# A change to a kernel

A Trainium2 kernel in Tile for eight cores. Each change is traced through the code before it is run; then its result is given, and at the end why.

## The inputs

From the reference program:

~~~python
D_MODEL = 2048
BATCH = 1
SEQ = 256
DEPTH = 1
DN_HEAD_DIM = 128
DN_HEADS = (D_MODEL // 2) // DN_HEAD_DIM
DN_WIDTH = DN_HEADS * DN_HEAD_DIM
CONV_WIDTH = 4
CHUNK = 64
POOL_WINDOWS = (2, 4, 8, 16)
POOL_GROUPS = len(POOL_WINDOWS)
POOL_WIDTH = D_MODEL - DN_WIDTH
POOL_GROUP_DIM = POOL_WIDTH // POOL_GROUPS
MIX_WIDTH = DN_WIDTH + POOL_WIDTH
IN_COLS = 4 * DN_WIDTH + 2 * DN_HEADS + POOL_WIDTH
N_EXPERTS = 16
N_GROUPS = 4
EXPERTS_PER_GROUP = N_EXPERTS // N_GROUPS
TOP_K = 2
D_EXPERT = 1024
DISPATCH_BLOCK = 128
PLE_DIM = 256
ALPHA = (2.0 * DEPTH) ** 0.25
BETA_INIT = (8.0 * DEPTH) ** -0.25
LN_EPS = 1e-5
RMS_EPS = 1e-6
kernel_name = "hybrid_deltanet_pool_groupmoe_deepnorm"
_drawn_inputs = setup_float32
def setup_float32(seed: int = 0) -> dict:
    key = jax.random.key(0)
    ks = jax.random.split(key, 24)
    f32 = jnp.float32
    nrm = lambda k, shape: jax.random.normal(k, shape, f32)
    dt = jnp.exp(jax.random.uniform(ks[5], (DEPTH, DN_HEADS), f32, math.log(1e-3), math.log(1e-1)))
    return {
        "x": nrm(ks[0], (BATCH, SEQ, D_MODEL)),
        "p": nrm(ks[1], (DEPTH, BATCH, SEQ, PLE_DIM)),
        "w_in": nrm(ks[2], (DEPTH, D_MODEL, IN_COLS)) * D_MODEL ** -0.5,
        "conv_w": nrm(ks[3], (DEPTH, CONV_WIDTH, 3 * DN_WIDTH)) * CONV_WIDTH ** -0.5,
        "a_log": jnp.log(jax.random.uniform(ks[4], (DEPTH, DN_HEADS), f32, 1.0, 16.0)),
        "dt_bias": dt + jnp.log(-jnp.expm1(-dt)),
        "dn_norm_w": 1.0 + 0.02 * nrm(ks[6], (DEPTH, DN_HEAD_DIM)),
        "pool_w": nrm(ks[7], (DEPTH, POOL_GROUPS, POOL_GROUP_DIM, POOL_GROUP_DIM)) * POOL_GROUP_DIM ** -0.5,
        "pool_scale": 1.0 + 0.1 * nrm(ks[8], (DEPTH, POOL_WIDTH)),
        "w_out": nrm(ks[9], (DEPTH, MIX_WIDTH, D_MODEL)) * (MIX_WIDTH ** -0.5 * BETA_INIT),
        "ln1_g": 1.0 + 0.02 * nrm(ks[10], (DEPTH, D_MODEL)),
        "ln1_b": 0.02 * nrm(ks[11], (DEPTH, D_MODEL)),
        "w_router": nrm(ks[12], (D_MODEL, N_EXPERTS)) * D_MODEL ** -0.5,
        "b_router": 0.01 * nrm(ks[13], (N_EXPERTS,)),
        "w_e_gate": nrm(ks[14], (DEPTH, N_EXPERTS, D_MODEL, D_EXPERT)) * D_MODEL ** -0.5,
        "w_e_up": nrm(ks[15], (DEPTH, N_EXPERTS, D_MODEL, D_EXPERT)) * D_MODEL ** -0.5,
        "w_e_down": nrm(ks[16], (DEPTH, N_EXPERTS, D_EXPERT, D_MODEL)) * (D_EXPERT ** -0.5 * BETA_INIT),
        "ln2_g": 1.0 + 0.02 * nrm(ks[17], (DEPTH, D_MODEL)),
        "ln2_b": 0.02 * nrm(ks[18], (DEPTH, D_MODEL)),
        "w_ple_proj": nrm(ks[19], (DEPTH, PLE_DIM, D_MODEL)) * (PLE_DIM ** -0.5 * BETA_INIT),
        "w_ple_gate": nrm(ks[20], (DEPTH, D_MODEL, D_MODEL)) * D_MODEL ** -0.5,
    }
def setup_float32(seed=0):
    import zlib
    import numpy as np
    out = dict(_drawn_inputs(seed))
    spreads = {}
    factors = {'dn_norm_w': 3.555, 'ln2_g': 2.948, 'ln2_b': 2.963}
    for name, (base, spread) in spreads.items():
        noise = np.random.default_rng([zlib.crc32(name.encode()), seed]).standard_normal(out[name].shape)
        drawn = base * np.exp(spread * noise) if base else spread * noise
        out[name] = __import__('jax').numpy.asarray(drawn.astype(out[name].dtype))
    for name, factor in factors.items():
        out[name] = (out[name] * factor).astype(out[name].dtype)
    return out
def setup_inputs():
    return {k: jnp.asarray(v).astype(jnp.bfloat16) for k, v in setup_float32(0).items()}
~~~

## The kernel

This version passes the check below. Parts that the changes do not touch are left out, as marked.

~~~python
import math
import ml_dtypes
import numpy as np
import concourse.bass as bass
import concourse.tile as tile
from concourse import mybir
from concourse.kernels.custom_comms.mesh import tile_mesh_allgather_device
BF = mybir.dt.bfloat16
F32 = mybir.dt.float32
F16 = mybir.dt.float16
I32 = mybir.dt.int32
ALU = mybir.AluOpType
ACT = mybir.ActivationFunctionType
AX = mybir.AxisListType
GROUP = [list(range(8))]
ALPHA = 2.0 ** 0.25
CORES = ("core_a", "core_b", "hbm")
WIN = 64
RING = 14
DEPTH = 4
DBG = None
def input_shard_spec():
# ... lines 23 to 55 left out
def kernel(tc, ins, outs):
# ... lines 57 to 61 left out
    SYNC = mybir.DependencyInfo(mybir.DependencyClass.Sync, mybir.DependencyReason.DATA)
    chain = []
    def wload(o, i):
        ins_ = nc.sync.dma_start(out=o, in_=i)
        if len(chain) >= DEPTH:
            tc.add_manual_dep(ins_.ins, chain[-DEPTH].ins.name, SYNC, reason="limit queued loads")
        chain.append(ins_)
        return ins_
    def dbg(name, ap):
        if DBG is not None:
            DBG(nc, name, ap)
    V, S, G, T = nc.vector, nc.scalar, nc.gpsimd, nc.tensor
    streams = iter(range(100))
    def allgather(o, i, pat):
        tile_mesh_allgather_device(tc, o, i, pat, replica_groups=GROUP, stream=next(streams))
    cpool_cm = tc.sbuf_pool(name="const", bufs=1)
    wpool_cm = tc.sbuf_pool(name="gu", bufs=1)
    ppool_cm = tc.psum_pool(name="psum", bufs=1)
    with cpool_cm as cp, wpool_cm as wp, ppool_cm as pp:
        def psum(name, shape=(128, 512), dt=F32):
            return pp.tile(list(shape), dt, name=name, tag="ps", bufs=4)
        def ctile(shape, dt, name, tag=None):
            return cp.tile(list(shape), dt, name=name, tag=tag or name)
        apool_cm = tc.sbuf_pool(name="pa", bufs=1)
        with apool_cm as ap_:
            def at(shape, dt, name, tag=None, bufs=1):
                return ap_.tile(list(shape), dt, name=name, tag=tag or name, bufs=bufs)
            ms_cm = tc.manual_schedule(engines={mybir.EngineType.PE})
            ms_cm.__enter__()
            wz = ctile([128, 512], BF, "wz")
            V.memset(wz[:], 0.0)
            S.preload_act_table_set("natural_log_exp_and_others")
            x = ctile([128, 2, 2048], BF, "x", "x8")
            xv = ins["x"][0].rearrange("(h p) d -> p h d", p=128)
            cb = ctile([128, 8, 128], BF, "cb")
            nc.scalar.dma_start(out=cb[:, 0:2].rearrange("p a b -> p (a b)"), in_=cb_d[:, 0:256])
            for q in range(4):
# ... lines 99 to 105 left out
            def load_head(t):
                for q in range(2):
                    wload(wq4[t][:, 8 * q:8 * q + 8], w_in[:, 8 * q:8 * q + 8, bass.ds(pid * 128 + t * 1024, 128)])
# ... lines 109 to 145 left out
            V.tensor_scalar(out=mneg[:], in0=uincl, scalar1=-1.0, scalar2=1e30, op0=ALU.add, op1=ALU.mult)
            eps6 = ctile([128, 4], F32, "eps6")
            V.memset(eps6[:, 0:1], 1e-6)
            V.memset(eps6[:, 1:2], math.log(128.0 ** -0.5))
            V.memset(eps6[:, 2:3], 1e-5)
            gu_ps = []
            for i in range(4):
                t_ = pp.tile([128, 2, 256], F32, name=f"gu_ps{i}")
                gu_ps.append(t_)
            wos = [at([128, 8, 256], BF, f"wo{w}", tag=f"wq{w}") for w in range(2)]
            wov = ins["w_out"][0].rearrange("(w r p) c -> p w r c", w=2, p=128)
            wload(wos[1][:], wov[:, 1])
            wload(wos[0][:], wov[:, 0])
            xs_ = at([128, 2, 256], BF, "xs_")
            wload(xs_[:], xv[:, :, bass.ds(pid * 256, 256)])
            lnrows = at([8, 4, 256], BF, "lnrows")
            for k, nm in enumerate(("ln1_g", "ln1_b", "ln2_g", "ln2_b")):
                nc.gpsimd.dma_start(out=lnrows[:, k, :], in_=ins[nm][0].rearrange("(r c) -> r c", r=8))
            wr = at([128, 16, 16], BF, "wr")
            nc.gpsimd.dma_start(out=wr[:], in_=ins["w_router"].rearrange("(p j) e -> p j e", j=16))
            ln1p = at([128, 2, 16], BF, "ln1p")
            nc.gpsimd.dma_start(out=ln1p[:, 0], in_=ins["ln1_g"][0].rearrange("(p j) -> p j", j=16))
            nc.gpsimd.dma_start(out=ln1p[:, 1], in_=ins["ln1_b"][0].rearrange("(p j) -> p j", j=16))
            wrs = at([128, 2, 16], BF, "wrs")
            nc.gpsimd.dma_start(out=wrs[:], in_=ins["w_router"][bass.ds(pid * 256, 256), :].rearrange("(k p) e -> p k e", p=128))
            brb = at([128, 16], BF, "brb")
            nc.gpsimd.dma_start(out=brb[:], in_=ins["b_router"].rearrange("(a e) -> a e", a=1).to_broadcast([128, 16]))
            g1s = at([128, 2], BF, "g1s")
            nc.gpsimd.dma_start(out=g1s[:], in_=ins["ln1_g"][0, bass.ds(pid * 256, 256)].rearrange("(k p) -> p k", p=128))
            g2s = at([128, 2], BF, "g2s")
            nc.gpsimd.dma_start(out=g2s[:], in_=ins["ln2_g"][0, bass.ds(pid * 256, 256)].rearrange("(k p) -> p k", p=128))
            lnsl = ctile([128, 4, 256], BF, "lnsl")
            for k, nm in enumerate(("ln1_g", "ln1_b", "ln2_g", "ln2_b")):
                nc.gpsimd.dma_start(out=lnsl[:, k, :], in_=ins[nm][:, bass.ds(pid * 256, 256)].to_broadcast([128, 256]))
            pb_ = at([128, 2, 256], BF, "pb_")
            wload(pb_[:], ins["p"][0, 0].rearrange("(h p) k -> p h k", p=128))
            wpp = at([128, 2, 256], BF, "wpp")
            wload(wpp[:], ins["w_ple_proj"][0].rearrange("(k p) c -> p k c", p=128))
            guw = []
            def load_gu(e):
                t_ = wp.tile([128, 2, 16, 128], BF, name=f"guw{e}", tag="guw", bufs=RING)
                for k, nm in enumerate(("w_e_gate", "w_e_up")):
                    for q in range(2):
                        wload(t_[:, k, 8 * q:8 * q + 8].rearrange("p (j t) c -> p j t c", t=2),
                              ins[nm][0, e].rearrange("(j p t) c -> p j t c", j=8, t=2)[:, 4 * q:4 * q + 4])
                guw.append(t_)
            for e in range(RING):
                load_gu(e)
            def warm(n, bank=2):
                for i in range(n):
                    T.matmul(gu_ps[(bank + i) % 4 if n == 8 else bank][:].rearrange("p a b -> p (a b)"), lhsT=wz[:, 0:128], rhs=wz[:], start=True, stop=True)
            warm(8, 0)
            xT = at([128, 8, 2, 256], BF, "xT")
            for j in range(8):
                pt = psum("xt_ps", (128, 2, 2, 128), BF)
                for t in range(2):
                    for h in range(2):
                        T.transpose(pt[:, t, h, :], x[:, h, j * 256 + t * 128:j * 256 + (t + 1) * 128], ident)
                (V.tensor_copy if j % 2 == 0 else S.copy)(out=xT[:, j].rearrange("p t n -> p (t n)"), in_=pt[:].rearrange("p t h n -> p (t h n)"))
            pcw = psum("pcw", (128, 3, 4), BF)
            for t in range(3):
                T.transpose(pcw[:, t, :], cw4[:, t, :], ident[0:4, 0:4])
            cwT = at([128, 12], F32, "cwT")
            V.tensor_copy(out=cwT[:], in_=pcw[:].rearrange("p a b -> p (a b)"))
# ... lines 210 to 216 left out
            PJ = [gu_ps[3][:, 0], gu_ps[0][:, 0], gu_ps[1][:, 0], gu_ps[0][:, 1]]
            PU = [gu_ps[2][:, 0], gu_ps[3][:, 1]]
            def projmm(t, c):
                mm(PJ[t], wq4[t][:, c, :], xT[:, c // 2, c % 2, :], c == 0, c == 15)
            def sigmoid(i, nm, shape=(128, 256)):
                s_ = at(list(shape), F32, nm)
                S.activation(out=s_[:], in_=i, func=ACT.Exp, scale=-1.0)
                S.activation(out=s_[:], in_=s_[:], func=ACT.Ln, bias=1.0)
                S.activation(out=s_[:], in_=s_[:], func=ACT.Exp, scale=-1.0)
                return s_
            CV = {}
            def conv(t):
                y = at([128, 256], F32, f"cv{t}")
                S.mul(out=y[:], in_=PJ[t], mul=cwT[:, 4 * t + 3:4 * t + 4])
                for d in (1, 2, 3):
                    V.scalar_tensor_tensor(out=y[:, d:256], in0=PJ[t][:, 0:256 - d], scalar=cwT[:, 4 * t + 3 - d:4 * t + 4 - d], in1=y[:, d:256], op0=ALU.mult, op1=ALU.add)
                CV[t] = (y, sigmoid(y[:], f"sg{t}"))
            def l2a(t):
                conv(t)
                y, sg = CV[t]
                V.tensor_mul(out=y[:], in0=y[:], in1=sg[:])
                sq = at([128, 256], BF, f"sq{t}")
                V.tensor_mul(out=sq[:], in0=y[:], in1=y[:])
                CV[t] = (y, sg, sq)
            def l2b(t, o):
                y, sg, sq = CV[t]
                pss = psum("pss", (128, 256))
                mm(pss[:], ones_b[:], sq[:], True, True)
                S.activation(out=sg[:], in_=pss[:], func=ACT.Ln, bias=eps6[:, 0:1])
                if t == 0:
                    S.activation(out=sg[:], in_=sg[:], func=ACT.Exp, scale=-0.5, bias=eps6[:, 1:2])
                else:
                    S.activation(out=sg[:], in_=sg[:], func=ACT.Exp, scale=-0.5)
                V.tensor_mul(out=o, in0=y[:], in1=sg[:])
# ... lines 251 to 262 left out
            F = []
            def fill(n):
                for _ in range(min(n, len(F))):
                    F.pop(0)()
            def f_v():
                conv(2)
                V.tensor_mul(out=vT[:], in0=CV[2][0][:], in1=CV[2][1][:])
            def f_q():
                l2b(0, qT)
                V.tensor_mul(out=qd1[:], in0=qT[:, 128:256], in1=egB[:])
            def f_aq():
                paq = psum("paq", (128, 2, 128))
                for h in range(2):
                    mm(paq[:, h], kT[:, h * 128:(h + 1) * 128], qT[:, h * 128:(h + 1) * 128], True, True)
                V.tensor_mul(out=aq[:], in0=paq[:], in1=dec[:])
            def umm(h, c):
                mm(PU[h], xT[:, c // 2, c % 2, h * 128:(h + 1) * 128], wu[:, c, :], c == 0, c == 15)
                if c == 15:
                    S.copy(out=u[:, h], in_=PU[h])
            def f_tk():
                ptk = psum("ptk", (128, 4, 128), F16)
                for h in range(2):
                    T.transpose(ptk[:, h], kT[:, h * 128:(h + 1) * 128], id16[:])
                    T.transpose(ptk[:, 2 + h], vT[:, h * 128:(h + 1) * 128], id16[:])
                V.tensor_scalar(out=kdec0[:], in0=ptk[:, 0], scalar1=dec[:, 0, 127:128], scalar2=None, op0=ALU.mult)
                V.tensor_copy(out=vt[:], in_=ptk[:, 2:4])
            def f_z():
                sgz = sigmoid(PJ[3], "sgz")
                V.scalar_tensor_tensor(out=zs[:], in0=PJ[3], scalar=nwf[:, 0:1], in1=sgz[:], op0=ALU.mult, op1=ALU.mult)
            def f_pd():
                pd = psum("pd", (128, 2, 256))
                for k in range(2):
                    mm(pd[:, k, :], u[:, 0, k * 128:(k + 1) * 128], mtab[:, 0, :], True, False)
                    mm(pd[:, k, 128:256], u[:, 1, k * 128:(k + 1) * 128], mtab[:, 1, 128:256], False, True)
                S.copy(out=dT[:], in_=pd[:])
            def f_yp():
                pyp = psum("pyp", (128, 256))
                for k in range(2):
                    mm(pyp[:], pw[:, k], dT[:, k], k == 0, k == 1)
                V.tensor_scalar(out=y1[:, 1], in0=pyp[:], scalar1=nwf[:, 1:2], scalar2=None, op0=ALU.mult)
                allgather(evp[:], y1[:, 1], "R p f -> S p R f")
            def later(f, *args):
                F.append(lambda: f(*args))
# ... lines 306 to 372 left out
            BT = at([128, 2, 128], BF, "BT")
            for h in range(2):
                V.scalar_tensor_tensor(out=BT[:, h], in0=pkk[:, h], scalar=beta[:, h:h + 1], in1=dec[:, h], op0=ALU.mult, op1=ALU.mult)
            def evac(h, o, i):
                if h == 0:
                    V.tensor_copy(out=o, in_=i)
                else:
                    S.copy(out=o, in_=i)
# ... lines 381 to 392 left out
            X, XT = [None, None], [None, None]
# ... lines 394 to 495 left out
            def mixT(w, ev, k):
                for R in range(8):
                    T.matmul(pmT[:, k], lhsT=wos[w][:, R, k * 128:(k + 1) * 128], rhs=ev[:, R, :], start=w == 1 and R == 0 and k == 0, stop=w == 0 and R == 7, skip_group_check=True)
            def mix(w, ev, h):
                for R in range(8):
                    T.matmul(pm[:, h], lhsT=ev[:, R, h * 128:(h + 1) * 128], rhs=wos[w][:, R, :], start=w == 1 and R == 0 and h == 0, stop=w == 0 and R == 7, skip_group_check=True)
# ... lines 502 to 549 left out
            with tc.issue_after(e2done.ins):
                plg = psum("plg", (128, 2, 2, 8), BF)
                for k in range(2):
                    for t in range(2):
                        T.transpose(plg[:, k, t, :], lnrows[:, k, t::2], ident[0:8, 0:8])
                gb1 = ctile([128, 2, 2, 8], F32, "gb1")
                V.tensor_copy(out=gb1[:], in_=plg[:])
                pl2 = psum("pl2", (128, 2, 2, 8), BF)
                for m in range(2):
                    for k in range(2):
                        T.transpose(pl2[:, m, k, :], lnrows[:, 2 + m, k * 128:(k + 1) * 128], ident[0:8, 0:8])
                gb2 = ctile([128, 2, 8, 2], BF, "gb2")
                V.tensor_copy(out=gb2[:].rearrange("p k r m -> p m k r"), in_=pl2[:])
                g2f = ctile([128, 2], F32, "g2f")
                V.tensor_copy(out=g2f[:], in_=g2s[:])
                ppT = psum("ppT", (128, 2, 2, 128), BF)
                for h in range(2):
                    for k in range(2):
                        T.transpose(ppT[:, k, h], pb_[:, h, k * 128:(k + 1) * 128], ident)
                pT = at([128, 2, 256], BF, "pT")
                S.copy(out=pT[:], in_=ppT[:].rearrange("p k h n -> p k (h n)"))
                hp = ctile([128, 2, 256], F32, "hp")
                for h in range(2):
                    ppp = psum("ppp", (128, 256))
                    for k in range(2):
                        mm(ppp[:], pT[:, k, h * 128:(h + 1) * 128], wpp[:, k], k == 0, k == 1)
                    S.mul(out=hp[:, h], in_=ppp[:], mul=0.5)
                hpb = ctile([128, 2, 256], F32, "hpb")
                io = ctile([128, 512], F16, "io")
                G.iota(io[:], [[1, 512]], base=0, channel_multiplier=0, allow_small_or_imprecise_dtypes=True)
                tm = ctile([128, 2, 16], F32, "tm")
                ti = ctile([128, 32], F32, "ti")
                G.iota(ti[:], [[0, 2], [1, 16]], base=0, channel_multiplier=0, allow_small_or_imprecise_dtypes=True)
                tiv = ti[:].rearrange("p (h e) -> p h e", h=2)
                V.tensor_scalar(out=tm[:], in0=tiv, scalar1=-(2.0 ** -21), scalar2=1.0, op0=ALU.mult, op1=ALU.add)
                pat = ctile([128, 32], F32, "pat")
                V.tensor_scalar(out=pat[:], in0=ti[:], scalar1=0.5, scalar2=None, op0=ALU.is_gt)
            warm(10, 3)
        bpool_cm = tc.sbuf_pool(name="pb", bufs=1, reuse_waits="tile")
        dpool_cm = tc.sbuf_pool(name="pdn", bufs=1, reuse_waits="tile")
        with dpool_cm as dp:
          hall = dp.tile([128, 9, 512], BF, name="hall")
          hidT = dp.tile([128, 768], BF, name="hidT")
          CwT = dp.tile([128, 4, 256], BF, name="CwT")
          ax1 = dp.tile([128, 2, 256], F32, name="ax1")
          axT = dp.tile([128, 2, 256], F32, name="axT")
          with bpool_cm as bp:
            def bt(shape, dt, name):
                return bp.tile(list(shape), dt, name=name)
# ... lines 599 to 677 left out
            mm(ppos[:, 2], ones_b[:], scn[:, 1], False, True)
            warm(5)
            pk = bt([128, 2, 2], F32, "pk")
            jk = bt([128, 2, 16], F32, "jk")
            P = bt([128, 2, 512], BF, "P")
            P1 = bt([128, 2, 512], BF, "P1")
            for h in range(2):
                for i, kk in enumerate((k1f, k2f)):
                    V.scalar_tensor_tensor(out=jk[:, h], in0=kk[:, h], scalar=1.0, in1=ppos[:, h], op0=ALU.mult, op1=ALU.mult, accum_out=pk[:, i, h:h + 1])
            for h in range(2):
                V.tensor_scalar(out=P1[:, h], in0=io[:], scalar1=pk[:, 0, h:h + 1], scalar2=None, op0=ALU.is_equal)
                lastP = V.scalar_tensor_tensor(out=P[:, h], in0=io[:], scalar=pk[:, 1, h:h + 1], in1=P1[:, h], op0=ALU.is_equal, op1=ALU.add)
            cnt = bt([128, 3, 16], I32, "cnt")
            with tc.issue_after(lastP.ins):
                V.tensor_copy(out=cnt[:, 0:2], in_=ppos[:, 2:4])
                V.tensor_reduce(out=cnt[:, 2, 0:8], in_=ppos[:, 3].rearrange("p (a b) -> p a b", b=2), axis=AX.X, op=ALU.max)
            xg = bt([128, 17 * 512], BF, "xg")
            V.memset(xg[:, 8192:8704], 0.0)
            xgv = xg[:, 0:8192].rearrange("p (r t n) -> p r t n", t=2, n=512)
            pxgs = {}
            def disp(i, h):
                R, t = i // 2, i % 2
                if h == 0:
                    pxgs[i] = psum("pxg")
                mm(pxgs[i][:], ns[h][R // 2][:, (R % 2) * 256 + t:(R % 2 + 1) * 256:2], P[:, h], h == 0, h == 1)
                if h == 0:
                    return
                if t == 0:
                    V.tensor_scalar(out=xgv[:, R, t, :], in0=pxgs[i][:], scalar1=gb1[:, 0, t, R:R + 1], scalar2=gb1[:, 1, t, R:R + 1], op0=ALU.mult, op1=ALU.add)
                else:
                    S.activation(out=xgv[:, R, t, :], in_=pxgs[i][:], func=ACT.Identity, scale=gb1[:, 0, t, R:R + 1], bias=gb1[:, 1, t, R:R + 1])
            for i in range(3):
# ... lines 710 to 715 left out
            tc.keep_in_program_order(S.preload_act_table_set("silu_and_others"))
            dbg("xg", xgv)
            _, st_pe = nc.values_load_multi_w_load_instructions(cnt[0:1, 0, :], [mybir.EngineType.PE], min_val=0, max_val=512, skip_runtime_bounds_check_because="an expert's first row is a sum of counts, at most 512")
            _, nn_pe = nc.values_load_multi_w_load_instructions(cnt[0:1, 2, 0:8], [mybir.EngineType.PE], min_val=0, max_val=256, skip_runtime_bounds_check_because="an expert has at most 256 tokens")
            _, st_v = nc.values_load_multi_w_load_instructions(cnt[0:1, 0, :], [mybir.EngineType.DVE], min_val=0, max_val=512, skip_runtime_bounds_check_because="an expert's first row is a sum of counts, at most 512")
            _, st_a = nc.values_load_multi_w_load_instructions(cnt[0:1, 0, :], [mybir.EngineType.Activation], min_val=0, max_val=512, skip_runtime_bounds_check_because="an expert's first row is a sum of counts, at most 512")
            gsem = tc.alloc_semaphore("gsem")
            xes = {}
            def window(e):
                xe = bp.tile([128, 2, 16, WIN], BF, name="xe", bufs=2)
                for q in range(2):
                    w_ = V.tensor_copy(out=xe[:, q], in_=xg[:, bass.ds(st_v[e + q], 8192)].rearrange("p (c n) -> p c n", n=512)[:, :, 0:WIN])
                    xes.setdefault("first", w_)
                xes[e] = xe
            window(0)
            firstx = xes["first"]
            with tc.issue_after(firstx.ins):
                V.memset(hall[:, 8, :], 0.0)
                for h in range(2):
                    V.tensor_tensor(out=hpb[:, h], in0=hp[:, h], in1=lnsl[:, 3], op=ALU.add)
            for e in range(0, 16, 2):
                for k in range(2):
                    if e + k >= RING:
                        load_gu(e + k)
                if e + 2 < 16:
                    window(e + 2)
                xe = xes[e]
                gus = [gu_ps[(e + q) % 4] for q in range(2)]
                with tc.tile_critical(done={(gsem, 1): [wz, *gus, guw[e], guw[e + 1], xe]}):
                    with T.If(nn_pe[e // 2] > WIN):
                        def over(c, first, lastc):
                            for q in range(2):
                                for k in range(2):
                                    if c is None:
                                        l_, r_ = wz[:, 0:128], wz[:, 0:256 - WIN]
                                    else:
                                        l_ = guw[e + q][:, k].rearrange("p c n -> p (c n)")[:, bass.ds(c * 128, 128)]
                                        r_ = xg[:, bass.ds(st_pe[e + q] + c * 512 + WIN, 256 - WIN)]
                                    mm(gus[q][:, k, WIN:256], l_, r_, first, lastc)
                        over(None, True, False)
                        with T.Fori(0, 16) as c:
                            over(c, False, False)
                        over(None, False, True)
                    for q in range(2):
                        for k in range(2):
                            for c in range(16):
                                last = mm(gus[q][:, k, 0:WIN], guw[e + q][:, k, c, :], xe[:, q, c, :], c == 0, c == 15)
                    last.then_inc(gsem, 1)
                for q in range(2):
                    h1 = bp.tile([128, 256], F32, name="h1", bufs=2)
                    S.activation(out=h1[:], in_=gus[q][:, 0], func=ACT.Silu)
                    V.tensor_tensor(out=hidT[:, bass.ds(st_v[e + q], 256)], in0=h1[:], in1=gus[q][:, 1], op=ALU.mult)
            with tc.issue_after(firstx.ins):
                wsum = bt([128, 2], F32, "wsum")
                wk = bt([128, 2, 2], F32, "wk")
                for i, kk in enumerate((k1f, k2f)):
                    V.tensor_tensor(out=jk[:], in0=kk, in1=ex[:], op=ALU.mult)
                    V.tensor_reduce(out=wk[:, i], in_=jk[:], axis=AX.X, op=ALU.add)
                V.tensor_tensor(out=wsum[:], in0=wk[:, 0], in1=wk[:, 1], op=ALU.add)
                V.reciprocal(out=wsum[:], in_=wsum[:])
                V.tensor_tensor(out=wk[:], in0=wk[:], in1=wsum[:].unsqueeze(1).to_broadcast([128, 2, 2]), op=ALU.mult)
                wd_ = bt([128, 2], F32, "wd_")
                V.tensor_tensor(out=wd_[:], in0=wk[:, 0], in1=wk[:, 1], op=ALU.subtract)
# ... lines 779 to 786 left out
                for h in range(2):
                    V.tensor_scalar(out=ax1[:, h], in0=r32[:, h], scalar1=rstd[:, h:h + 1], scalar2=nmr[:, h:h + 1], op0=ALU.mult, op1=ALU.add)
                    V.scalar_tensor_tensor(out=ax1[:, h], in0=ax1[:, h], scalar=ALPHA, in1=lnsl[:, 0], op0=ALU.mult, op1=ALU.mult)
                    V.scalar_tensor_tensor(out=ax1[:, h], in0=lnsl[:, 1], scalar=ALPHA, in1=ax1[:, h], op0=ALU.mult, op1=ALU.add)
                    pxt = psum("pxt", (128, 2, 128))
                    for k in range(2):
                        T.transpose(pxt[:, k], ax1[:, h, k * 128:(k + 1) * 128], identf[:])
                    V.tensor_copy(out=axT[:, :, h * 128:(h + 1) * 128], in_=pxt[:])
                for k in range(2):
                    V.tensor_scalar(out=axT[:, k], in0=axT[:, k], scalar1=g2f[:, k:k + 1], scalar2=None, op0=ALU.mult)
          epool_cm = tc.sbuf_pool(name="pe", bufs=1, reuse_waits="tile")
          with epool_cm as ep:
            def et(shape, dt, name):
                return ep.tile(list(shape), dt, name=name)
            wds = []
            for e in range(0, 16, 2):
                t_ = wp.tile([128, 2, 8, 256], BF, name=f"wd{e}", tag="guw", bufs=RING)
                for k in range(2):
                    for q in range(2):
                        wload(t_[:, k, 4 * q:4 * q + 4], ins["w_e_down"][0, e + k].rearrange("(r p) c -> p r c", p=128)[:, 4 * q:4 * q + 4])
                wds.append(t_)
            allgather(hall[:, 0:8, :], hidT[:, 0:512], "R p f -> S p R f")
            YT = [et([128, 768], BF, f"YT{k}") for k in range(2)]
            dsem = tc.alloc_semaphore("dsem")
            wg = wp.tile([128, 8, 2, 256], BF, name="wg", tag="guw", bufs=RING)
            wgv = ins["w_ple_gate"][0].rearrange("(r k p) c -> p r k c", r=8, k=2)
            wload(wg[:, 0:4], wgv[:, 0:4])
            wload(wg[:, 4:8], wgv[:, 4:8])
            warm(20)
            ms_cm.__exit__(None, None, None)
            ms2 = tc.manual_schedule(engines={mybir.EngineType.PE, mybir.EngineType.DVE, mybir.EngineType.Activation})
            ms2.__enter__()
            mh = et([128, 2], F32, "mh")
            V.memset(mh[:, 0:1], -0.5)
            V.memset(mh[:, 1:2], 0.5)
            hes = []
            hf = hall[:].rearrange("p r n -> p (r n)")
            def hwin(e):
                he = ep.tile([128, 2, 8, WIN], BF, name=f"he{e}")
                for q in range(2):
                    V.tensor_copy(out=he[:, q], in_=hf[:, bass.ds(st_v[e + q], 4096)].rearrange("p (r n) -> p r n", n=512)[:, :, 0:WIN])
                hes.append(he)
            hwin(0)
            hwin(2)
            for e in range(0, 16, 2):
                wdt = wds[e // 2]
                if e > 8:
                    for i in range(2):
                        T.matmul(gu_ps[e % 4][:].rearrange("p a b -> p (a b)"), lhsT=wz[:, 0:128], rhs=wz[:], start=True, stop=True)
                yps = [gu_ps[(e + q) % 4] for q in range(2)]
                if e + 4 < 16:
                    hwin(e + 4)
                he = hes[e // 2]
                with tc.tile_critical(done={(dsem, 1): [wz, *yps, wdt, he]}):
                    with T.If(nn_pe[e // 2] > WIN):
                        def over2(c, first, lastc):
                            for q in range(2):
                                for k in range(2):
                                    if c is None:
                                        l_, r_ = wz[:, 0:128], wz[:, 0:256 - WIN]
                                    else:
                                        l_ = wdt[:, q].rearrange("p r c -> p (r c)")[:, bass.ds(c * 256 + k * 128, 128)]
                                        r_ = hf[:, bass.ds(st_pe[e + q] + c * 512 + WIN, 256 - WIN)]
                                    mm(yps[q][:, k, WIN:256], l_, r_, first, lastc)
                        over2(None, True, False)
                        with T.Fori(0, 8) as c:
                            over2(c, False, False)
                        over2(None, False, True)
                    for q in range(2):
                        for k in range(2):
                            for R in range(8):
                                last = mm(yps[q][:, k, 0:WIN], wdt[:, q, R, k * 128:(k + 1) * 128], he[:, q, R, :], R == 0, R == 7)
                    last.then_inc(dsem, 1)
                for q in range(2):
                    V.tensor_copy(out=YT[0][:, bass.ds(st_v[e + q], 256)], in_=yps[q][:, 0])
                    S.copy(out=YT[1][:, bass.ds(st_a[e + q], 256)], in_=yps[q][:, 1])
            Y = et([128, 4, 256], BF, "Y")
            warm(4, 0)
            for g in range(2):
                py_ = psum("py_", (128, 2, 2, 128), BF)
                for q in range(2):
                    for k in range(2):
                        T.transpose(py_[:, q, k], YT[k][:, (2 * g + q) * 128:(2 * g + q + 1) * 128], ident)
                (V.tensor_copy if g == 0 else S.copy)(out=Y[:, 2 * g:2 * g + 2], in_=py_[:].rearrange("p q k c -> p q (k c)"))
            r2 = et([128, 2, 256], F32, "r2")
            jk2 = et([128, 256], F32, "jk2")
            ev4 = []
            warm(2, 1)
            for h in range(2):
                hs = slice(h * 128, (h + 1) * 128)
                e4i = et([128, 130], F32, f"e4i{h}")
                e4b = e4i[:, 0:128].bitcast(BF)
                pr2 = psum("pr2", (128, 256))
# ... lines 880 to 887 left out
                for k in range(2):
                    V.scalar_tensor_tensor(out=e4b[:, k * 128:(k + 1) * 128], in0=prt2[:, k], scalar=g2f[:, k:k + 1], in1=axT[:, k, hs], op0=ALU.mult, op1=ALU.add)
                ev = et([128, 8, 130], F32, f"ev4{h}")
                allgather(ev[:], e4i[:], "R p f -> S p R f")
                ev4.append(ev)
            dbg("r2", r2[:])
            ov = out[0].rearrange("(h p) (r c) -> p r h c", p=128, r=8)
            r2g = et([128, 2, 256], F32, "r2g")
            for h in range(2):
                V.tensor_tensor(out=r2g[:, h], in0=r2[:, h], in1=lnsl[:, 2], op=ALU.mult)
            pgw2 = psum("pgw2", (2, 256))
            for R in range(8):
                for k in range(2):
                    mm(pgw2[:], gb2[:, k, R, :], wg[:, R, k, :], R == 0 and k == 0, R == 7 and k == 1)
            gw = et([2, 256], F32, "gw")
            S.copy(out=gw[:], in_=pgw2[:])
            ms = [et([128, 2], F32, f"ms{h}") for h in range(2)]
            va2 = [et([128, 2], F32, f"va2{h}") for h in range(2)]
            rs2 = [et([128, 2], F32, f"rs2{h}") for h in range(2)]
            msT = [et([2, 128], F32, f"msT{h}") for h in range(2)]
            x2 = et([128, 2, 256], F32, "x2")
            lo = et([128, 2, 256], F32, "lo")
            pg = [psum("pg", (128, 256)) for h in range(2)]
            def stat(h):
                sm2 = et([128, 2], F32, f"sm2{h}")
                V.tensor_reduce(out=sm2[:], in_=ev4[h][:, :, 128:130].rearrange("p r f -> p f r"), axis=AX.X, op=ALU.add)
                V.tensor_scalar(out=ms[h][:, 0:1], in0=sm2[:, 0:1], scalar1=-1.0 / 2048, scalar2=None, op0=ALU.mult)
                V.tensor_scalar(out=va2[h][:, 0:1], in0=sm2[:, 1:2], scalar1=1.0 / 2048, scalar2=None, op0=ALU.mult)
                V.scalar_tensor_tensor(out=va2[h][:, 1:2], in0=ms[h][:, 0:1], scalar=ms[h][:, 0:1], in1=va2[h][:, 0:1], op0=ALU.mult, op1=ALU.min)
                V.tensor_scalar(out=va2[h][:, 0:1], in0=va2[h][:, 0:1], scalar1=va2[h][:, 1:2], scalar2=1e-5, op0=ALU.subtract, op1=ALU.add)
                G.tensor_tensor(out=rs2[h][:, 0:1], in0=va2[h][:, 0:1], in1=mh[:, 0:1], op=ALU.pow)
            def stat2(h):
                V.tensor_mul(out=ms[h][:, 1:2], in0=va2[h][:, 0:1], in1=rs2[h][:, 0:1])
                V.tensor_scalar(out=rs2[h][:, 1:2], in0=rs2[h][:, 0:1], scalar1=0.5, scalar2=None, op0=ALU.mult)
            def gate(h, Rs):
                for R in Rs:
                    for k in range(2):
                        mm(pg[h][:], ev4[h][:, R, k * 64:(k + 1) * 64].bitcast(BF), wg[:, R, k, :], R == 0 and k == 0, False)
            def msrow(h):
                pms = psum("pms", (2, 128))
                T.transpose(pms[:], ms[h][:], identf[:])
                S.copy(out=msT[h][:], in_=pms[:])
            def close(h):
                mm(pg[h][:], msT[h][:], gw[:], False, True)
                S.activation(out=lo[:, h], in_=pg[h][:], func=ACT.Tanh, scale=rs2[h][:, 1:2])
            def normed(h):
                V.scalar_tensor_tensor(out=x2[:, h], in0=lnsl[:, 2], scalar=ms[h][:, 0:1], in1=r2g[:, h], op0=ALU.mult, op1=ALU.add)
                V.scalar_tensor_tensor(out=x2[:, h], in0=x2[:, h], scalar=rs2[h][:, 0:1], in1=hpb[:, h], op0=ALU.mult, op1=ALU.add)
            def store(h):
                V.tensor_mul(out=lo[:, h], in0=lo[:, h], in1=hp[:, h])
                e5i = et([128, 256], BF, f"e5i{h}")
                V.tensor_tensor(out=e5i[:], in0=lo[:, h], in1=x2[:, h], op=ALU.add)
                ev5 = et([128, 8, 256], BF, f"ev5{h}")
                allgather(ev5[:], e5i[:], "R p f -> S p R f")
                nc.sync.dma_start(out=ov[:, :, h, :], in_=ev5[:])
# ... lines 943 to 959 left out
~~~

## The check

Each version is built for the chip and then run in the instruction-level simulator with its race detector on. The run must end, and the outputs must be finite and agree with the reference within bounds. A version can fail by a data race, a semaphore race, a deadlock, NaN or inf, wrong values, a read of memory that it has not written, or a refusal by the build. The simulator fills memory that was never written with NaN and refuses most reads of bytes that still belong to an earlier tile. Tile gives a tile its slot at its first write; tiles of one tag take their slots in the order in which the code first writes them, while other ready work may be reordered; a deadlock over slots is found when the kernel is built.

## Change 1, to the kernel above

~~~diff
--- before.py
+++ after.py
@@ -78,8 +78,20 @@
     wpool_cm = tc.sbuf_pool(name="gu", bufs=1)
     ppool_cm = tc.psum_pool(name="psum", bufs=1)
     with cpool_cm as cp, wpool_cm as wp, ppool_cm as pp:
+        psb = [pp.tile([128, 2, 256], F32, name=f"psb{i}") for i in range(4)]
+        turn = [0]
+        def bank():
+            turn[0] += 1
+            return psb[turn[0] % 4]
         def psum(name, shape=(128, 512), dt=F32):
-            return pp.tile(list(shape), dt, name=name, tag="ps", bufs=4)
+            v = bank()[:].rearrange("p a b -> p (a b)")
+            if dt != F32:
+                v = v.bitcast(dt)
+            v = v[0:shape[0], 0:math.prod(shape[1:])]
+            names = "abcd"[:len(shape) - 1]
+            if len(names) > 1:
+                v = v.rearrange(f"p ({' '.join(names)}) -> p {' '.join(names)}", **dict(zip(names, shape[1:])))
+            return v
         def ctile(shape, dt, name, tag=None):
             return cp.tile(list(shape), dt, name=name, tag=tag or name)
         apool_cm = tc.sbuf_pool(name="pa", bufs=1)
@@ -157,7 +169,6 @@
             wload(wos[1][:], wov[:, 1])
             wload(wos[0][:], wov[:, 0])
             xs_ = at([128, 2, 256], BF, "xs_")
-            wload(xs_[:], xv[:, :, bass.ds(pid * 256, 256)])
             lnrows = at([8, 4, 256], BF, "lnrows")
             for k, nm in enumerate(("ln1_g", "ln1_b", "ln2_g", "ln2_b")):
                 nc.gpsimd.dma_start(out=lnrows[:, k, :], in_=ins[nm][0].rearrange("(r c) -> r c", r=8))
@@ -175,12 +186,8 @@
             g2s = at([128, 2], BF, "g2s")
             nc.gpsimd.dma_start(out=g2s[:], in_=ins["ln2_g"][0, bass.ds(pid * 256, 256)].rearrange("(k p) -> p k", p=128))
             lnsl = ctile([128, 4, 256], BF, "lnsl")
-            for k, nm in enumerate(("ln1_g", "ln1_b", "ln2_g", "ln2_b")):
+            for k, nm in enumerate(("ln1_g", "ln1_b")):
                 nc.gpsimd.dma_start(out=lnsl[:, k, :], in_=ins[nm][:, bass.ds(pid * 256, 256)].to_broadcast([128, 256]))
-            pb_ = at([128, 2, 256], BF, "pb_")
-            wload(pb_[:], ins["p"][0, 0].rearrange("(h p) k -> p h k", p=128))
-            wpp = at([128, 2, 256], BF, "wpp")
-            wload(wpp[:], ins["w_ple_proj"][0].rearrange("(k p) c -> p k c", p=128))
             guw = []
             def load_gu(e):
                 t_ = wp.tile([128, 2, 16, 128], BF, name=f"guw{e}", tag="guw", bufs=RING)
@@ -195,6 +202,7 @@
                 for i in range(n):
                     T.matmul(gu_ps[(bank + i) % 4 if n == 8 else bank][:].rearrange("p a b -> p (a b)"), lhsT=wz[:, 0:128], rhs=wz[:], start=True, stop=True)
             warm(8, 0)
+            G.tensor_copy(out=xs_[:], in_=x[:, :, bass.ds(pid * 256, 256)])
             xT = at([128, 8, 2, 256], BF, "xT")
             for j in range(8):
                 pt = psum("xt_ps", (128, 2, 2, 128), BF)
@@ -562,19 +570,6 @@
                 V.tensor_copy(out=gb2[:].rearrange("p k r m -> p m k r"), in_=pl2[:])
                 g2f = ctile([128, 2], F32, "g2f")
                 V.tensor_copy(out=g2f[:], in_=g2s[:])
-                ppT = psum("ppT", (128, 2, 2, 128), BF)
-                for h in range(2):
-                    for k in range(2):
-                        T.transpose(ppT[:, k, h], pb_[:, h, k * 128:(k + 1) * 128], ident)
-                pT = at([128, 2, 256], BF, "pT")
-                S.copy(out=pT[:], in_=ppT[:].rearrange("p k h n -> p k (h n)"))
-                hp = ctile([128, 2, 256], F32, "hp")
-                for h in range(2):
-                    ppp = psum("ppp", (128, 256))
-                    for k in range(2):
-                        mm(ppp[:], pT[:, k, h * 128:(h + 1) * 128], wpp[:, k], k == 0, k == 1)
-                    S.mul(out=hp[:, h], in_=ppp[:], mul=0.5)
-                hpb = ctile([128, 2, 256], F32, "hpb")
                 io = ctile([128, 512], F16, "io")
                 G.iota(io[:], [[1, 512]], base=0, channel_multiplier=0, allow_small_or_imprecise_dtypes=True)
                 tm = ctile([128, 2, 16], F32, "tm")
@@ -690,7 +685,9 @@
             cnt = bt([128, 3, 16], I32, "cnt")
             with tc.issue_after(lastP.ins):
                 V.tensor_copy(out=cnt[:, 0:2], in_=ppos[:, 2:4])
-                V.tensor_reduce(out=cnt[:, 2, 0:8], in_=ppos[:, 3].rearrange("p (a b) -> p a b", b=2), axis=AX.X, op=ALU.max)
+                V.tensor_reduce(out=cnt[:, 2, 0:1], in_=ppos[:, 3, 0:2], axis=AX.X, op=ALU.max)
+                V.tensor_reduce(out=cnt[:, 2, 1:4], in_=ppos[:, 3, 2:14].rearrange("p (a b) -> p a b", b=4), axis=AX.X, op=ALU.max)
+                V.tensor_reduce(out=cnt[:, 2, 4:5], in_=ppos[:, 3, 14:16], axis=AX.X, op=ALU.max)
             xg = bt([128, 17 * 512], BF, "xg")
             V.memset(xg[:, 8192:8704], 0.0)
             xgv = xg[:, 0:8192].rearrange("p (r t n) -> p r t n", t=2, n=512)
@@ -716,35 +713,35 @@
             tc.keep_in_program_order(S.preload_act_table_set("silu_and_others"))
             dbg("xg", xgv)
             _, st_pe = nc.values_load_multi_w_load_instructions(cnt[0:1, 0, :], [mybir.EngineType.PE], min_val=0, max_val=512, skip_runtime_bounds_check_because="an expert's first row is a sum of counts, at most 512")
-            _, nn_pe = nc.values_load_multi_w_load_instructions(cnt[0:1, 2, 0:8], [mybir.EngineType.PE], min_val=0, max_val=256, skip_runtime_bounds_check_because="an expert has at most 256 tokens")
+            _, nn_pe = nc.values_load_multi_w_load_instructions(cnt[0:1, 2, 0:5], [mybir.EngineType.PE], min_val=0, max_val=256, skip_runtime_bounds_check_because="an expert has at most 256 tokens")
             _, st_v = nc.values_load_multi_w_load_instructions(cnt[0:1, 0, :], [mybir.EngineType.DVE], min_val=0, max_val=512, skip_runtime_bounds_check_because="an expert's first row is a sum of counts, at most 512")
             _, st_a = nc.values_load_multi_w_load_instructions(cnt[0:1, 0, :], [mybir.EngineType.Activation], min_val=0, max_val=512, skip_runtime_bounds_check_because="an expert's first row is a sum of counts, at most 512")
             gsem = tc.alloc_semaphore("gsem")
             xes = {}
-            def window(e):
-                xe = bp.tile([128, 2, 16, WIN], BF, name="xe", bufs=2)
-                for q in range(2):
+            SECS = [(0, 2), (2, 4), (6, 4), (10, 4), (14, 2)]
+            def window(i):
+                e, m = SECS[i]
+                xe = bp.tile([128, 4, 16, WIN], BF, name="xe", bufs=2)
+                for q in range(m):
                     w_ = V.tensor_copy(out=xe[:, q], in_=xg[:, bass.ds(st_v[e + q], 8192)].rearrange("p (c n) -> p c n", n=512)[:, :, 0:WIN])
                     xes.setdefault("first", w_)
-                xes[e] = xe
+                xes[i] = xe
             window(0)
             firstx = xes["first"]
             with tc.issue_after(firstx.ins):
                 V.memset(hall[:, 8, :], 0.0)
-                for h in range(2):
-                    V.tensor_tensor(out=hpb[:, h], in0=hp[:, h], in1=lnsl[:, 3], op=ALU.add)
-            for e in range(0, 16, 2):
-                for k in range(2):
+            for i, (e, m) in enumerate(SECS):
+                for k in range(m):
                     if e + k >= RING:
                         load_gu(e + k)
-                if e + 2 < 16:
-                    window(e + 2)
-                xe = xes[e]
-                gus = [gu_ps[(e + q) % 4] for q in range(2)]
-                with tc.tile_critical(done={(gsem, 1): [wz, *gus, guw[e], guw[e + 1], xe]}):
-                    with T.If(nn_pe[e // 2] > WIN):
+                if i + 1 < len(SECS):
+                    window(i + 1)
+                xe = xes[i]
+                gus = gu_ps[0:m] if i % 2 == 0 else [bank() for q in range(m)]
+                with tc.tile_critical(done={(gsem, 1): [wz, *gus, *guw[e:e + m], xe, xg]}):
+                    with T.If(nn_pe[i] > WIN):
                         def over(c, first, lastc):
-                            for q in range(2):
+                            for q in range(m):
                                 for k in range(2):
                                     if c is None:
                                         l_, r_ = wz[:, 0:128], wz[:, 0:256 - WIN]
@@ -756,12 +753,12 @@
                         with T.Fori(0, 16) as c:
                             over(c, False, False)
                         over(None, False, True)
-                    for q in range(2):
+                    for q in range(m):
                         for k in range(2):
                             for c in range(16):
                                 last = mm(gus[q][:, k, 0:WIN], guw[e + q][:, k, c, :], xe[:, q, c, :], c == 0, c == 15)
                     last.then_inc(gsem, 1)
-                for q in range(2):
+                for q in range(m):
                     h1 = bp.tile([128, 256], F32, name="h1", bufs=2)
                     S.activation(out=h1[:], in_=gus[q][:, 0], func=ACT.Silu)
                     V.tensor_tensor(out=hidT[:, bass.ds(st_v[e + q], 256)], in0=h1[:], in1=gus[q][:, 1], op=ALU.mult)
@@ -798,20 +795,26 @@
           with epool_cm as ep:
             def et(shape, dt, name):
                 return ep.tile(list(shape), dt, name=name)
-            wds = []
-            for e in range(0, 16, 2):
-                t_ = wp.tile([128, 2, 8, 256], BF, name=f"wd{e}", tag="guw", bufs=RING)
-                for k in range(2):
+            wds = {}
+            for e, m in [(i, 2) for i in range(0, 14, 2)] + [(14, 1), (15, 1)]:
+                t_ = wp.tile([128, m, 8, 256], BF, name=f"wd{e}", tag="guw", bufs=RING)
+                for k in range(m):
                     for q in range(2):
                         wload(t_[:, k, 4 * q:4 * q + 4], ins["w_e_down"][0, e + k].rearrange("(r p) c -> p r c", p=128)[:, 4 * q:4 * q + 4])
-                wds.append(t_)
+                    wds[e + k] = (t_, k)
             allgather(hall[:, 0:8, :], hidT[:, 0:512], "R p f -> S p R f")
             YT = [et([128, 768], BF, f"YT{k}") for k in range(2)]
             dsem = tc.alloc_semaphore("dsem")
+            pb_ = et([128, 2, 256], BF, "pb_")
+            wload(pb_[:], ins["p"][0, 0].rearrange("(h p) k -> p h k", p=128))
+            wpp = et([128, 2, 256], BF, "wpp")
+            wload(wpp[:], ins["w_ple_proj"][0].rearrange("(k p) c -> p k c", p=128))
             wg = wp.tile([128, 8, 2, 256], BF, name="wg", tag="guw", bufs=RING)
             wgv = ins["w_ple_gate"][0].rearrange("(r k p) c -> p r k c", r=8, k=2)
             wload(wg[:, 0:4], wgv[:, 0:4])
             wload(wg[:, 4:8], wgv[:, 4:8])
+            for k, nm in enumerate(("ln2_g", "ln2_b")):
+                wload(lnsl[:, 2 + k, :], ins[nm][:, bass.ds(pid * 256, 256)].to_broadcast([128, 256]))
             warm(20)
             ms_cm.__exit__(None, None, None)
             ms2 = tc.manual_schedule(engines={mybir.EngineType.PE, mybir.EngineType.DVE, mybir.EngineType.Activation})
@@ -821,47 +824,63 @@
             V.memset(mh[:, 1:2], 0.5)
             hes = []
             hf = hall[:].rearrange("p r n -> p (r n)")
-            def hwin(e):
-                he = ep.tile([128, 2, 8, WIN], BF, name=f"he{e}")
-                for q in range(2):
+            DSECS = [(0, 2, 0), (2, 4, 1), (6, 4, 2), (10, 2, 3), (12, 2, 3), (14, 1, 4), (15, 1, 4)]
+            def hwin(i):
+                if i >= len(DSECS):
+                    return
+                e, m, _ = DSECS[i]
+                he = ep.tile([128, m, 8, WIN], BF, name=f"he{e}")
+                for q in range(m):
                     V.tensor_copy(out=he[:, q], in_=hf[:, bass.ds(st_v[e + q], 4096)].rearrange("p (r n) -> p r n", n=512)[:, :, 0:WIN])
                 hes.append(he)
             hwin(0)
-            hwin(2)
-            for e in range(0, 16, 2):
-                wdt = wds[e // 2]
-                if e > 8:
-                    for i in range(2):
-                        T.matmul(gu_ps[e % 4][:].rearrange("p a b -> p (a b)"), lhsT=wz[:, 0:128], rhs=wz[:], start=True, stop=True)
-                yps = [gu_ps[(e + q) % 4] for q in range(2)]
-                if e + 4 < 16:
-                    hwin(e + 4)
-                he = hes[e // 2]
-                with tc.tile_critical(done={(dsem, 1): [wz, *yps, wdt, he]}):
-                    with T.If(nn_pe[e // 2] > WIN):
+            hwin(1)
+            for i, (e, m, c_) in enumerate(DSECS):
+                nb = (m + 1) // 2
+                if i in (1, 3, 4):
+                    bk = [bank() for _ in range(2 * nb)]
+                elif i == 6:
+                    bk = gu_ps[2:4]
+                else:
+                    bk = gu_ps[0:2 * nb]
+                yv = lambda q, k: bk[k * nb + q // 2][:, q % 2]
+                if i > 2:
+                    for _ in range(2 if m > 1 else 1):
+                        T.matmul(bk[0][:].rearrange("p a b -> p (a b)"), lhsT=wz[:, 0:128], rhs=wz[:], start=True, stop=True)
+                hwin(i + 2)
+                he = hes[i]
+                wt = lambda q: wds[e + q][0][:, wds[e + q][1]]
+                tl = list({id(wds[e + q][0]): wds[e + q][0] for q in range(m)}.values())
+                with tc.tile_critical(done={(dsem, 1): [wz, *bk, *tl, he, hall]}):
+                    with T.If(nn_pe[c_] > WIN):
                         def over2(c, first, lastc):
-                            for q in range(2):
+                            for q in range(m):
                                 for k in range(2):
                                     if c is None:
                                         l_, r_ = wz[:, 0:128], wz[:, 0:256 - WIN]
                                     else:
-                                        l_ = wdt[:, q].rearrange("p r c -> p (r c)")[:, bass.ds(c * 256 + k * 128, 128)]
+                                        l_ = wt(q).rearrange("p r c -> p (r c)")[:, bass.ds(c * 256 + k * 128, 128)]
                                         r_ = hf[:, bass.ds(st_pe[e + q] + c * 512 + WIN, 256 - WIN)]
-                                    mm(yps[q][:, k, WIN:256], l_, r_, first, lastc)
+                                    mm(yv(q, k)[:, WIN:256], l_, r_, first, lastc)
                         over2(None, True, False)
                         with T.Fori(0, 8) as c:
                             over2(c, False, False)
                         over2(None, False, True)
-                    for q in range(2):
+                    for q in range(m):
                         for k in range(2):
                             for R in range(8):
-                                last = mm(yps[q][:, k, 0:WIN], wdt[:, q, R, k * 128:(k + 1) * 128], he[:, q, R, :], R == 0, R == 7)
+                                last = mm(yv(q, k)[:, 0:WIN], wt(q)[:, R, k * 128:(k + 1) * 128], he[:, q, R, :], R == 0, R == 7)
                     last.then_inc(dsem, 1)
-                for q in range(2):
-                    V.tensor_copy(out=YT[0][:, bass.ds(st_v[e + q], 256)], in_=yps[q][:, 0])
-                    S.copy(out=YT[1][:, bass.ds(st_a[e + q], 256)], in_=yps[q][:, 1])
+                for q in range(m):
+                    V.tensor_copy(out=YT[0][:, bass.ds(st_v[e + q], 256)], in_=yv(q, 0))
+                    S.copy(out=YT[1][:, bass.ds(st_a[e + q], 256)], in_=yv(q, 1))
+            ppT = psum("ppT", (128, 2, 2, 128), BF)
+            for h in range(2):
+                for k in range(2):
+                    T.transpose(ppT[:, k, h], pb_[:, h, k * 128:(k + 1) * 128], ident)
+            pT = et([128, 2, 256], BF, "pT")
+            S.copy(out=pT[:], in_=ppT[:].rearrange("p k h n -> p k (h n)"))
             Y = et([128, 4, 256], BF, "Y")
-            warm(4, 0)
             for g in range(2):
                 py_ = psum("py_", (128, 2, 2, 128), BF)
                 for q in range(2):
@@ -871,7 +890,12 @@
             r2 = et([128, 2, 256], F32, "r2")
             jk2 = et([128, 256], F32, "jk2")
             ev4 = []
-            warm(2, 1)
+            hp = et([128, 2, 256], F32, "hp")
+            ppp = gu_ps[1]
+            for h in range(2):
+                for k in range(2):
+                    mm(ppp[:, h], pT[:, k, h * 128:(h + 1) * 128], wpp[:, k], k == 0, k == 1)
+            S.mul(out=hp[:], in_=ppp[:], mul=0.5)
             for h in range(2):
                 hs = slice(h * 128, (h + 1) * 128)
                 e4i = et([128, 130], F32, f"e4i{h}")
@@ -895,6 +919,9 @@
             r2g = et([128, 2, 256], F32, "r2g")
             for h in range(2):
                 V.tensor_tensor(out=r2g[:, h], in0=r2[:, h], in1=lnsl[:, 2], op=ALU.mult)
+            hpb = et([128, 2, 256], F32, "hpb")
+            for h in range(2):
+                V.tensor_tensor(out=hpb[:, h], in0=hp[:, h], in1=lnsl[:, 3], op=ALU.add)
             pgw2 = psum("pgw2", (2, 256))
             for R in range(8):
                 for k in range(2):
~~~

### Trace

1. The diff, hunk by hunk.
   - `psum()` no longer takes tag "ps" with 4 slots. It returns views of four fixed tiles `psb0..3`, in turn.
   - The `xs_` load becomes `G.tensor_copy` from `x`.
   - `lnsl[:, 2:4]`, `pb_`, `wpp`, `pT`, `hp` and `hpb` move to the pool "pe" or late loads, and the `ppT` transposes move behind the down pass.
   - `cnt[:, 2, 0:8]` becomes five maxima, and `nn_pe` gets five registers.
   - Gate/up runs in sections of 2,4,4,4,2 experts, on `gu_ps` or `psb`. `xe` doubles, and the critical's list gains `xg`.
   - `wd` for 14 and 15 are separate tiles.
   - The down pass has seven sections, with two experts sharing a bank.
   - `warm(4, 0)` and `warm(2, 1)` go. `ppp` uses `gu_ps[1]`.

2. PSUM space. `psb` is [128,2,256] F32, 2 KiB or one bank each: 4 banks. `gu_ps` is 4 more. The total is 8, which is what a partition has.

3. View legality. `psum("pxg")` has one name, so no rearrange. `(128,2,2,128)` BF: the bitcast gives 1024 columns, the slice 512, and the rearrange `p (a b c)` fits. `(2,256)` slices two partitions. `ptk` F16 takes 512 of 1024. The passing code already bitcasts an AP to BF (`e4b`) and indexes it. Every use printed indexes or rearranges, which a view allows.

4. Can rotation overwrite a live value? Formerly a fifth tile waited for any free slot; now call n+4 lands on call n's bank whatever is live. Tile still orders each write after reads that precede it in program order, so only a read written after call n+4 is in danger. `f_aq`, `f_tk`, `f_pd`, `f_yp`, `l2b`, `xt_ps`, `plg` and `pl2` each consume before the next four calls. `ppos` is last read by the `cnt` ops, before the first `pxg`. At the tail: `pgw2` on turn t, `pg` on t+1 and t+2, `pms` on t+3 and t+4. The second `pms` returns to `pgw2`'s bank, whose `S.copy` into `gw` is earlier in program order; both `pg` keep theirs. `pkk`, `pm`, `pmT` and the `disp` loop's order sit in left-out lines and are not decided here.

5. `xs_`. The copy reads `x[:, :, pid*256 : +256]`, the same elements as `xv` sliced that way if `x` holds `xv` (its loads are left out; the transposes read all 2048 columns of it as such). Both operands are SBUF, so GpSimd may do it. Tile makes the next tile that takes the slot of tag "x8" wait for it.

6. Counts. `cnt[:,2,0]` = max of experts 0-1; `1:4` = `ppos[:,3,2:14]` as 3 by 4, experts 2-5, 6-9, 10-13; `4` = 14-15. These match `SECS` (0,2),(2,4),(6,4),(10,4),(14,2). The three reduces write 1, 3 and 1 elements, all of the `0:5` the registers load.

7. Gate/up trips. Trip 0: `gu_ps[0:2]`, `xe` slot 0, `guw[0:2]`. Trip 1: four `bank()` calls, four distinct banks, `xe` slot 1. Trip 2: `gu_ps[0:4]`, waiting on trip 0's Silu and multiply. Trip 4: experts 14 and 15, `xe` slot 0 with only q=0,1 written and only those read. `window(2)` writes slot 0 after trip 0's critical has signalled, and that critical does not need `window(2)`: no cycle.

8. Are columns 64:256 of `psb` written when trip 1's `If` is not taken? The Silu and the multiply together read all 256 columns of both halves. The sixteen `pxg` tiles are 512 F32 wide over four banks in rotation, so each bank is fully written, with finite values. The excess lands in `hidT[:, st+64:st+256]`. An expert not over 64 has its successor start at most 64 later, and the Vector writes come in expert order, so it is overwritten up to row 512, the total of the counts. Only `0:512` is gathered.

9. Ring slots: 16 `guw`, 9 `wd`, 1 `wg` over 14. `guw14` and `guw15` take the slots of 0 and 1, freed by section 0; section 4 needs them. `wd0..wd12` take 2-8, `wd14` and `wd15` take 9 and 10, `wg` takes 11, freed by sections 1 to 3. No section waits for a load behind it. The chain only adds waits on earlier loads.

10. Down trips. i=0: m=2, nb=1, `yv(q,k)=bk[k][:,q]` on `gu_ps[0:2]`. i=1: nb=2, four `psb`, `bk[2k+q//2][:,q%2]`, eight distinct halves. i=3,4: two `psb` each. i=5: m=1 on `gu_ps[0:2]`; i=6 on `gu_ps[2:4]`. `bk`, `nb` and `m` are used inside their own trip, so late binding is harmless. `hes` is appended 0, 1, then i+2, one ahead of need; `hwin(7)` returns.

11. Does a start by expert q=1 spoil q=0 in the shared bank? The Trainium skill's PSUM page says a first matmul clears the written bits over the whole bank, not the data. In `over2(None, True, False)` q=0 writes zeros and q=1's start then clears q=0's bits. The next matmul into q=0 overwrites with c=0's product, which equals adding to zero, and later ones add. The window groups (R=0..7) run one after another, each finished before the next start. Values survive.

12. Stale columns in the down pass: `psb` and `gu_ps` are fully written by then. `YT` writes go in expert order on Vector and on Scalar, so rows 0:512 end right. `i > 2` warm-ups write zeros to `bk[0]` before the section.

13. Semaphores: each critical still carries one `then_inc(…, 1)` on its last PE matmul; the same skill page says MATMULs start and complete in program order, so the `over` matmuls are done too. The added `xg` and `hall` are tiles that the bodies read too.

14. Late operands. `pb_`, `wpp` loaded before `ppT` and `ppp` read them. `ppp[:, 0]` then `[:, 1]` in `gu_ps[1]`, after section 5's copies out of it (tracked); `S.mul` reads both. `hp` is written before `hpb` and `store`. `lnsl[:, 2]` and `[:, 3]` are written by the loads before `r2g`, `hpb` and `normed`; the printed earlier reads use only 0 and 1. A row-broadcast source is a plain HWDGE copy.

15. SBUF: `xe` grows 8 KiB in "pb" while the constants lose 4 KiB (`hp`, `hpb`); "pe" gains 7 KiB against the same 4; `he` still sums to 16 KiB. "pa" shrinks 3 KiB. The total cannot be formed from the printed lines.

16. Weighing. No printed line yields a fault. The riskiest new access is the full-width Silu read of `psb` in section 1, closed by the 512-wide `pxg` writes. What remains is a long-lived `psum` value in unseen lines (wrong values), and the 4 KiB net growth in "pb". The forecast is a pass.

Verdict before the run: it passes the check (chance of passing: 72 in 100).

### Result

The version passed the check.

## Why change 1 passed

A near version read memory that it had not written, or went out of bounds:

~~~text
concourse.bass_interp.WorkerFailure: Worker process crashed during simulation: 1 (exit code 1), 2 (exit code 1), 3 (exit code 1), 4 (exit code 1), 5 (exit code 1), 6 (exit code 1), 7 (exit code 1), 8 (exit code 1)
Worker 1 raised RuntimeError: Attempt to read data for psum tensor gus_1368 (id: 75) accessed memory that's potentially conflicting with
- pxg_1135 (line 82, id: 72)
(The other workers' errors are in this exception's `raised`, and on stderr.)
~~~

From that version to this one:

~~~diff
--- before.py
+++ after.py
@@ -79,6 +79,18 @@
     ppool_cm = tc.psum_pool(name="psum", bufs=1)
     with cpool_cm as cp, wpool_cm as wp, ppool_cm as pp:
+        psb = [pp.tile([128, 2, 256], F32, name=f"psb{i}") for i in range(4)]
+        turn = [0]
+        def bank():
+            turn[0] += 1
+            return psb[turn[0] % 4]
         def psum(name, shape=(128, 512), dt=F32):
-            return pp.tile(list(shape), dt, name=name, tag="ps", bufs=4)
+            v = bank()[:].rearrange("p a b -> p (a b)")
+            if dt != F32:
+                v = v.bitcast(dt)
+            v = v[0:shape[0], 0:math.prod(shape[1:])]
+            names = "abcd"[:len(shape) - 1]
+            if len(names) > 1:
+                v = v.rearrange(f"p ({' '.join(names)}) -> p {' '.join(names)}", **dict(zip(names, shape[1:])))
+            return v
         def ctile(shape, dt, name, tag=None):
             return cp.tile(list(shape), dt, name=name, tag=tag or name)
@@ -726,5 +738,5 @@
                     window(i + 1)
                 xe = xes[i]
-                gus = gu_ps[0:m] if i % 2 == 0 else [psum("gus", (128, 2, 256)) for q in range(m)]
+                gus = gu_ps[0:m] if i % 2 == 0 else [bank() for q in range(m)]
                 with tc.tile_critical(done={(gsem, 1): [wz, *gus, *guw[e:e + m], xe, xg]}):
                     with T.If(nn_pe[i] > WIN):
@@ -827,5 +839,5 @@
                 nb = (m + 1) // 2
                 if i in (1, 3, 4):
-                    bk = [psum("yb", (128, 2, 256)) for _ in range(2 * nb)]
+                    bk = [bank() for _ in range(2 * nb)]
                 elif i == 6:
                     bk = gu_ps[2:4]
~~~

The easiest place to break was section 1's Silu, `S.activation(out=h1[:], in_=gus[q][:, 0], func=ACT.Silu)`, with the multiply that reads `gus[q][:, 1]`. Together they read all 256 columns of both halves. When the `If` is not taken, the matmuls write only `gus[q][:, k, 0:WIN]`, so columns 64 to 255 hold whatever was there before.

The near version took `psum("gus", (128, 2, 256))`, a new tile in a slot of tag "ps". Its run was refused: reading `gus_1368` met memory that still belonged to `pxg_1135`. The message names the two tiles, not the reading instruction; in the printed code only the Silu and the multiply read a `gus` tile. The rule, that most reads of bytes of an earlier tile are refused, comes from the check and the message.

In this version `gus` is `bank()`, one of the four fixed `psb` tiles, and `pxg` is a view of those same tiles. The old columns therefore belong to the tile being read. They were written: the sixteen `pxg` calls are 512 F32 wide and go round the four banks, so each bank is filled with finite numbers.

The excess columns go to `hidT` columns that later experts overwrite, or to columns from 512 on, which `hidT[:, 0:512]` leaves out. The down pass's `bk = [bank() ...]` is kept right in the same way; whether the near version would fail there too is not run.

On a chip. No chip run of this version is shown, and a pass in the simulator leaves that open.

The trace in hindsight. The forecast was right. Step 8 decided it: it asked about columns 64:256 and closed them with the sixteen 512-wide `pxg` writes in rotation and the overwriting order in `hidT`; step 12 did the same for the down pass. Neither said that one tile's ownership of the bytes is what the checker needs, which the near version's message shows.

Step 4's words "`pms` on t+3 and t+4" and its return to the `pgw2` bank recount right if those calls follow in that order with no other call between; that order is partly in left-out lines. Step 4 left `pkk`, `pm`, `pmT` and the `disp` order undecided, and step 15 left the SBUF total unformed; the pass settles both for the simulator and build. Step 5 rested on left-out loads of `x`. One detail of step 10 is off by one: `hwin(i + 2)` runs in trip i before `hes[i]` is read, so the windows are made two ahead of need, not one; nothing turned on it.

To carry over. When a matmul writes part of a PSUM tile and a later read takes the whole, check that the remaining columns were written earlier through the same tile, and that the surplus results are overwritten or left out.
